# A change to a kernel

A Trainium2 kernel in raw Bass for eight cores. Each change is traced through the code before it is run; then its result is given, and at the end why.

## The inputs

From the reference program:

~~~python
D_MODEL = 1024
BATCH = 4
SEQ = 8192
DEPTH = 4
N_MIXERS = 2
EPS = 1e-6
CHUNK = 128
A_WIDTH = 2 * D_MODEL
A_GROUPS = 8
A_GROUP_DIM = A_WIDTH // A_GROUPS
B_WINDOWS = (2, 4, 8, 16)
B_GROUPS = len(B_WINDOWS)
B_WIDTH = D_MODEL
B_GROUP_DIM = B_WIDTH // B_GROUPS
D_FF = ((8 * D_MODEL + 3 * 256 - 1) // (3 * 256)) * 256
N_A_LAYERS = (DEPTH + 1) // 2
N_B_LAYERS = DEPTH // 2
kernel_name = 'hybrid_gmlp_pool_swiglu_trunk'
def setup_inputs(seed: int = 0) -> dict:
    key = jax.random.key(seed)
    ks = jax.random.split(key, 20)
    f32 = jnp.float32
    d = D_MODEL
    x = jax.random.normal(ks[0], (BATCH, SEQ, d), f32)
    a_w_in = jax.random.normal(ks[1], (N_A_LAYERS, d, 2 * A_WIDTH), f32) * d ** -0.5
    a_ln_g = 1.0 + 0.02 * jax.random.normal(ks[2], (N_A_LAYERS, A_WIDTH), f32)
    a_ln_b = 0.02 * jax.random.normal(ks[3], (N_A_LAYERS, A_WIDTH), f32)
    a_w_s = jnp.tril(jax.random.normal(ks[4], (N_A_LAYERS, A_GROUPS, CHUNK, CHUNK), f32) * CHUNK ** -0.5)
    a_b_s = 1.0 + 0.1 * jax.random.normal(ks[5], (N_A_LAYERS, A_GROUPS, CHUNK), f32)
    a_w_out = jax.random.normal(ks[6], (N_A_LAYERS, A_WIDTH, d), f32) * A_WIDTH ** -0.5
    b_w_in = jax.random.normal(ks[7], (N_B_LAYERS, d, B_WIDTH), f32) * d ** -0.5
    b_w_grp = jax.random.normal(ks[8], (N_B_LAYERS, B_GROUPS, B_GROUP_DIM, B_GROUP_DIM), f32) * B_GROUP_DIM ** -0.5
    b_scale = 1.0 + 0.1 * jax.random.normal(ks[9], (N_B_LAYERS, B_WIDTH), f32)
    b_w_out = jax.random.normal(ks[10], (N_B_LAYERS, B_WIDTH, d), f32) * B_WIDTH ** -0.5
    mix_pre_g = 1.0 + 0.02 * jax.random.normal(ks[11], (DEPTH, d), f32)
    mix_post_g = 1.0 + 0.02 * jax.random.normal(ks[12], (DEPTH, d), f32)
    ffn_pre_g = 1.0 + 0.02 * jax.random.normal(ks[13], (DEPTH, d), f32)
    ffn_post_g = 1.0 + 0.02 * jax.random.normal(ks[14], (DEPTH, d), f32)
    ffn_w_gate = jax.random.normal(ks[15], (DEPTH, d, D_FF), f32) * d ** -0.5
    ffn_w_up = jax.random.normal(ks[16], (DEPTH, d, D_FF), f32) * d ** -0.5
    ffn_w_down = jax.random.normal(ks[17], (DEPTH, D_FF, d), f32) * D_FF ** -0.5
    return {'x': x, 'a_w_in': a_w_in, 'a_ln_g': a_ln_g, 'a_ln_b': a_ln_b,
            'a_w_s': a_w_s, 'a_b_s': a_b_s, 'a_w_out': a_w_out,
            'b_w_in': b_w_in, 'b_w_grp': b_w_grp, 'b_scale': b_scale, 'b_w_out': b_w_out,
            'mix_pre_g': mix_pre_g, 'mix_post_g': mix_post_g,
            'ffn_pre_g': ffn_pre_g, 'ffn_post_g': ffn_post_g,
            'ffn_w_gate': ffn_w_gate, 'ffn_w_up': ffn_w_up, 'ffn_w_down': ffn_w_down}
~~~

## The kernel

This version passes the check below. Parts that the changes do not touch are left out, as marked.

~~~python
import numpy as np
import concourse.bass as bass
import concourse.mybir as mybir
from concourse.bass_utils import run_bass_kernel_spmd
F32 = mybir.dt.float32
BF16 = mybir.dt.bfloat16
I32 = mybir.dt.int32
AF = mybir.ActivationFunctionType
ALU = mybir.AluOpType
AX = mybir.AxisListType
NCORES = 8
D = 1024
KC = 8
T = 512
NCHUNK = 33
SKIP = 31
DFF = 2816
NJ = DFF // 128
NJP = NJ // 2
EPS = 1e-6
MAGIC = float(0x5F3759DF)
GC_LNG, GC_LNB, GC_BSC, GC_N = 0, 32, 64, 80
BASE = 16512
PIECE = 8192
W_BYTES = 135168
DN_OFF = NJP * PIECE
class Op:
    __slots__ = ("eng", "fn", "deps", "sig", "sigidx", "dsem", "dval", "pos", "gidx", "clk", "ckey")
    def __init__(self, eng, fn, dsem=None, dval=0):
# ... lines 30 to 34 left out
        self.dsem = dsem
        self.dval = dval
class Sched:
    ENGS = ("pe", "act", "dve", "pool", "sp")
# ... lines 39 to 44 left out
    def add(self, eng, fn, reads=(), writes=(), dsem=None, after=()):
        if dsem is not None:
            self.dma_count[dsem] = self.dma_count.get(dsem, 0) + 16
            op = Op(eng, fn, dsem, self.dma_count[dsem])
            op.ckey = ("dma", id(dsem))
# ... lines 50 to 56 left out
        deps = {id(d): d for d in after}
        res = self.res
        for k in reads:
            rec = res.get(k)
            if rec is not None and rec[0] is not None:
                deps[id(rec[0])] = rec[0]
        for k in writes:
            rec = res.get(k)
            if rec is not None:
                if rec[0] is not None:
# ... lines 67 to 70 left out
        for d in deps.values():
            if d is op:
                continue
            if d.dsem is None and op.dsem is None and d.eng == eng and eng == "pe":
                continue
            cand.append(d)
        ek = self.eclk[eng]
        cand.sort(key=lambda d: -d.gidx)
        for d in cand:
            if ek.get(d.ckey, 0) >= d.pos:
                continue
            op.deps.append(d)
# ... lines 83 to 88 left out
        rkey = op.ckey if op.dsem is None else (op.ckey, op.pos)
        for k in reads:
            rec = res.get(k)
            if rec is None:
# ... lines 93 to 95 left out
        for k in writes:
            res[k] = [op, {}]
        self.ops[eng].append(op)
        return op
    def emit(self, nc, engsem):
        for e in self.ENGS:
            for op in self.ops[e]:
                for d in op.deps:
                    if d.dsem is None:
                        d.sig = True
        for e in self.ENGS:
            n = 0
            for op in self.ops[e]:
                if op.dsem is None and op.sig:
# ... lines 110 to 112 left out
        def run(eng_name, eng):
            seen = {}
            for op in ops[eng_name]:
                need = {}
                for d in op.deps:
                    if d.dsem is not None:
                        sem, val = d.dsem, d.dval
                    else:
                        sem, val = engsem[d.eng], d.sigidx
                    k = id(sem)
                    if k not in need or need[k][1] < val:
                        need[k] = (sem, val)
                for k, (sem, val) in need.items():
                    if seen.get(k, 0) < val:
                        eng.wait_ge(sem, val)
                        seen[k] = val
                inst = op.fn(eng)
                if op.dsem is not None:
                    inst.then_inc(op.dsem, 16)
                elif op.sig:
                    inst.then_inc(engsem[eng_name], 1)
        with nc.Block() as block:
            @block.tensor
            def _(e):
                run("pe", e)
            @block.scalar
            def _(e):
                run("act", e)
            @block.vector
            def _(e):
                run("dve", e)
            @block.gpsimd
            def _(e):
                run("pool", e)
            @block.sync
            def _(e):
                run("sp", e)
                for sem, cnt in self.dma_count.items():
                    e.wait_ge(sem, cnt)
def split_chunks(n):
# ... lines 153 to 156 left out
    for s in sizes:
        out.append(list(range(c, c + s)))
        c += s
    return out
class Tile_:
    def __init__(self, pidx, kind, layer, i, chunks, last):
        self.pidx, self.kind, self.layer, self.i = pidx, kind, layer, i
        self.chunks, self.last = chunks, last
        self.n = len(chunks) * 128
def build_nc():
    nc = bass.Bass("TRN2", target_bir_lowering=False)
    S = Sched()
    def dram(name, shape, dt=F32, kind="ExternalInput"):
        return nc.dram_tensor(name, list(shape), dt, kind=kind).ap()
    x_in = dram("x_in", [NCHUNK, 128, D])
    y_out = dram("y_out", [NCHUNK, 128, D], kind="ExternalOutput")
    xs = nc.dram_tensor("xs", [NCHUNK, 128, D], F32).ap()
    hs = nc.dram_tensor("hs", [NCHUNK, 128, D], BF16).ap()
    w_gu = dram("w_gu", [4, NJP, 128, 4096])
    w_dn = dram("w_dn", [4, 128, NJ * D])
    w_av = dram("w_av", [2, 4, 128, 4096])
    w_au = dram("w_au", [2, 4, 128, 4096])
# ... lines 179 to 182 left out
    gains = dram("gains", [16, D])
    gvec_d = dram("gvec", [128, GC_N])
    wsT_d = dram("a_w_sT", [2, 128, 1024])
    bs_d = dram("a_b_s", [2, 1024])
    maskT_d = dram("maskT", [128, 128])
# ... lines 188 to 190 left out
    class Buf:
        def __init__(self, name, off, cols, dt):
            self.esz = 2 if dt == BF16 else 4
            self.off = off
            self.cols = cols
            self.t = nc.alloc_sbuf_tensor_at(name, [128, cols], dt, offset=BASE + off)
        def v(self, c0=0, n=None):
            if n is None:
                n = self.cols - c0
            return self.t[:, c0:c0 + n]
        def k(self, c0=0, n=None):
            if n is None:
                n = self.cols - c0
            lo = self.off + c0 * self.esz
            hi = lo + n * self.esz
            return tuple(range(lo // KG, (hi + KG - 1) // KG))
    o = W_BYTES
    NXR, NHB, NST = 4, 2, 8
    XR = [Buf("XR%d" % i, o + i * 4096, 1024, F32) for i in range(NXR)]
    o += NXR * 4096
    HB = [Buf("HB%d" % i, o + i * 2048, 1024, BF16) for i in range(NHB)]
    o += NHB * 2048
    TMP = Buf("TMP", o, 1024, F32)
    MSA = [Buf("MSA%d" % i, o + i * 2048, 512, F32) for i in range(2)]
    o += 4096
    GPRE = Buf("GPRE", o, 1024, F32)
    o += 4096
    GPOST = Buf("GPOST", o, 1024, F32)
    o += 4096
    H = [Buf("H%d" % i, o + i * 8192, 4096, BF16) for i in range(2)]
    o += 16384
    GREG = o
    G = Buf("G", GREG, NJ * T, BF16)
# ... lines 224 to 234 stand in the diff
    IDN = Buf("IDN", o, 128, BF16)
    o += 256
    GV = Buf("GV", o, GC_N, F32)
    o += 512
    LN = Buf("LN", o, 64, F32)
    o += 256
    ST = [Buf("ST%d" % i, o + i * 64, 16, F32) for i in range(NST)]
    o += NST * 64
    assert BASE + o <= 229344, o
    GU = [Buf("GU%d" % i, i * PIECE, 4096, BF16) for i in range(NJP)]
    DN = Buf("DN", DN_OFF, NJ * D, BF16)
    WV = [Buf("WV%d" % i, 16384 + i * PIECE, 4096, BF16) for i in range(4)]
# ... lines 247 to 258 stand in the diff
    WBO = Buf("WBO", 12288, KC * D, BF16)
    PM = Buf("PM", 49152, 3 * 512, BF16)
    WBI = Buf("WBI", 57344, KC * D, BF16)
    W2 = Buf("W2", 73728, KC * D, BF16)
    ps = nc.alloc_psum_tensor("ps", [128, 4096], F32)
    engsem = {e: nc.alloc_semaphore("sem_" + e) for e in ("pe", "act", "dve", "pool")}
    sems = {}
    def sem(name):
        if name not in sems:
# ... lines 268 to 274 stand in the diff
        kw = {}
        if scale is not None:
            kw["scale"] = scale
        if accum is not None:
            kw["accum_out"] = accum
        return S.add("act", lambda e: e.activation(out=out, in_=in_, func=func, **kw), reads, writes)
    def dve(fn, reads, writes):
        return S.add("dve", fn, reads, writes)
    def kb(b, n=1):
# ... lines 284 to 290 stand in the diff
        return b
    def pair():
        if rot["b"] % 2:
            rot["b"] = (rot["b"] + 1) % 8
        b = rot["b"]
        rot["b"] = (b + 2) % 8
        return b
    def stat():
# ... lines 299 to 305 stand in the diff
    tiles = []
    for pidx, (kind, layer) in enumerate(passes):
        cs = split_chunks(NCHUNK)
        for i, c in enumerate(cs):
            tiles.append(Tile_(pidx, kind, layer, i, c, i == len(cs) - 1))
    for i, t in enumerate(tiles):
        t.idx = i
        t.h = H[i % 2]
    first = tiles[0]
    pre_list = [(t, c) for t in tiles for c in t.chunks if t.pidx == 0]
    post_list = [(t, c) for t in tiles for c in t.chunks]
# ... lines 317 to 344 stand in the diff
        dve(lambda e: e.tensor_scalar(out=x, in0=b.v(0, w), scalar1=EPS * 256.0, scalar2=None, op0=ALU.add), ks, ks)
        dve(lambda e: e.tensor_scalar(out=y.bitcast(I32), in0=x.bitcast(I32), scalar1=-0.5, scalar2=MAGIC,
                                      op0=ALU.mult, op1=ALU.add), ks, ks)
        for a in (3.0, 12.0):
            if w == 1:
                dve(lambda e: e.scalar_tensor_tensor(out=c, in0=y, scalar=y, in1=x, op0=ALU.mult, op1=ALU.mult),
                    ks, ks)
            else:
                dve(lambda e: e.tensor_tensor(out=c, in0=y, in1=y, op=ALU.mult), ks, ks)
                dve(lambda e: e.tensor_tensor(out=c, in0=c, in1=x, op=ALU.mult), ks, ks)
            dve(lambda e, a=a: e.scalar_tensor_tensor(out=y, in0=c, scalar=a, in1=y, op0=ALU.subtract,
                                                      op1=ALU.mult, reverse0=True), ks, ks)
    def square(src, keys, junk, s, col):
        return act(junk.v(), src, AF.Square, keys, junk.k() + (("st", s),), scale=0.5, accum=ST[s].v(col, 1))
    def normed(xb, gain, hb, s, col):
        r = ST[s].v(4 + col, 1)
        dve(lambda e: e.scalar_tensor_tensor(out=hb.v(), in0=xb.v(), scalar=r, in1=gain.v(), op0=ALU.mult,
                                             op1=ALU.mult), xb.k() + gain.k() + (("st", s),), hb.k())
    def hcols(t, ci):
        o_ = t.h.v().rearrange("p (k t) -> p k t", k=KC)[:, :, ci * 128:(ci + 1) * 128]
        return o_, tuple(x for k in range(KC) for x in t.h.k(k * T + ci * 128, 128))
    def pre0():
        q = cnt["pre"]
        cnt["pre"] = q + 1
        t, c = pre_list[q]
# ... lines 370 to 376 stand in the diff
            o_, keys = hcols(t, t.chunks.index(c))
            S.add("sp", lambda e: e.dma_start_transpose(out=o_, in_=hb.v()), hb.k(), keys,
                  dsem=sem("tr%d_%d" % (t.idx % 2, t.chunks.index(c))))
        if t is not first:
            xp_load()
        return op, hb
    def tr0(t, ci, hb):
        o_, keys = hcols(t, ci)
        b = single()
        pb = bank(b).bitcast(BF16)
        for k in range(KC):
            p_, i_ = pb[:, k * 128:(k + 1) * 128], hb.v(k * 128, 128)
            S.add("pe", lambda e, p_=p_, i_=i_: e.transpose(p_, i_, IDN.v()), hb.k(k * 128, 128) + IDN.k(), kb(b))
        return act(o_, pb.rearrange("p (k t) -> p k t", k=KC), AF.Copy, kb(b), keys)
    hq = []
    def hload(i):
        if i - 1 < len(tiles):
            hall(tiles[i - 1])
        if i < len(tiles) and tiles[i].pidx > 0:
            for ci in range(len(tiles[i].chunks)):
                hq.append((tiles[i], ci))
    def hone():
# ... lines 399 to 406 stand in the diff
        if hq and hq[0][0].idx <= last["t"] + 1:
            hone()
    def hall(t):
        while hq and hq[0][0] is t:
            hone()
    pending = []
    def finish(s, col, hb, i):
        q, t, c = pending.pop(0)
        xb = XR[q % NXR]
        if t.pidx < npass - 1:
            normed(xb, GPRE, hb, s, col)
            dma("sp", "hs%d" % i, hs[c], hb.v(), hb.k(), (("hs", c),))
        xr_load()
        if q + 1 < len(post_list) and post_list[q + 1][0].pidx != t.pidx and t.pidx + 2 < npass:
            load_gain(GPRE, "gpre", gain_row(t.pidx + 2, False))
    def flush():
        if not pending:
            return
# ... lines 425 to 433 stand in the diff
        t, c = post_list[q]
# ... lines 435 to 444 stand in the diff
                                             op1=ALU.mult), kb(b, 2) + GPOST.k() + (("st", s),), TMP.k())
        dve(lambda e: e.tensor_tensor(out=xb.v(), in0=TMP.v(), in1=xb.v(), op=ALU.add), TMP.k() + xb.k(), xb.k())
        if t.pidx == npass - 1:
            dma("sp", "st%d" % (q % NXR), y_out[c], xb.v(), xb.k(), ())
# ... lines 449 to 472 stand in the diff
        wload("bi%d" % q, WBI, q * 4096, 4096, w_bi[j][:, q * 4096:(q + 1) * 4096])
    def ld_bo(j, q):
        wload("bo%d" % q, WBO, q * 4096, 4096, w_bo[j][:, q * 4096:(q + 1) * 4096])
    def ld_b(j, jp):
        if jp == 0:
            dma("sp", "wgf", WGF.v(), w_bg[j], (), WGF.k())
        elif jp in (4, 5):
            ld_bo(j, jp - 4)
        elif jp == 7:
            wload("pm", PM, 0, 1536, pm_d)
        elif jp in (8, 9):
            ld_bi(j, jp - 8)
    def ld_ws(j):
        dma("sp", "ws", WSA[j].v(), wsT_d[j], (), WSA[j].k())
        dma("sp", "mask", MASK.v(), maskT_d, (), MASK.k())
    def ld_bs(j):
        dma("sp", "bs", BSB.v(), bs_d[j].partition_broadcast(128), (), BSB.k())
    def next_pass(t):
        return passes[t.pidx + 1] if t.pidx + 1 < npass else None
    def project(lhs, lkeys, nk, rhs, rkeys):
        b = pair()
        for k in range(nk):
            for hf in range(2):
                last["pe"] = mm(bank(b + hf), lhs(k), rhs(k, hf), k == 0, k == nk - 1, lkeys(k) + rkeys(k, hf), kb(b + hf))
        return b
    def run_deferred():
        if deferred:
            deferred.pop(0)()
    def run_todo(op):
        if todo:
# ... lines 503 to 513 stand in the diff
            b = pair()
            for hf in range(2):
                for k in range(KC):
                    c0 = hf * 2048 + k * 256 + jj * 128
                    pe = mm(bank(b + hf, n), GU[jp].v(c0, 128), h.v(k * T, n), k == 0, k == KC - 1,
                            GU[jp].k(c0, 128) + h.k(k * T, n), kb(b + hf))
            act(SG.v(0, n), bank(b, n), AF.Silu, kb(b), SG.k(0, n))
            o_, a_, s_ = G.v(j * T, n), bank(b + 1, n), SG.v(0, n)
            dve(lambda e, o_=o_, a_=a_, s_=s_: e.tensor_tensor(out=o_, in0=a_, in1=s_, op=ALU.mult),
                kb(b + 1) + SG.k(0, n), G.k(j * T, n))
            if np_ is not None and jj == 1:
# ... lines 525 to 530 stand in the diff
                    ld_b(np_[1] // 2, jp)
            if jn == 2 and not deferred:
                flush()
            if jn % 2 == 1:
# ... lines 535 to 548 stand in the diff
            in1=MASK.v().unsqueeze(1).broadcast_to([128, 8, 128]), op=ALU.mult), WSA[j].k() + MASK.k(), WSM.k())
    def setup_bias(j):
        b = pair()
        for hf in range(2):
            mm(bank(b + hf), ONE.v(), WSM.v(hf * 512, 512), True, True, ONE.k() + WSM.k(hf * 512, 512), kb(b + hf))
        for fc in range(16):
            g = fc // 2
            dve(lambda e, fc=fc, g=g: e.scalar_tensor_tensor(
                out=BIAS.v(fc * 128, 128), in0=ps[:, b * 512 + g * 128:b * 512 + (g + 1) * 128],
                scalar=GV.v(GC_LNB + j * 16 + fc, 1), in1=BSB.v(g * 128, 128), op0=ALU.mult, op1=ALU.add),
                kb(b, 2) + GV.k() + BSB.k(g * 128, 128), BIAS.k(fc * 128, 128))
    def ln_v(lo, hi):
        n = hi - lo
        kr = tuple(("ln", i) for ci in range(lo, hi) for i in (4 * ci, 4 * ci + 1, 4 * ci + 2, 4 * ci + 3, 16 + ci))
        ks = tuple(("lnc", ci) for ci in range(lo, hi))
        def c(i):
            return LN.v(i + lo, n)
        def op(fn, reads=()):
            dve(fn, ks + reads, ks)
        op(lambda e: e.tensor_reduce(out=c(20), in_=LN.v(4 * lo, 4 * n).rearrange("p (c v) -> p c v", v=4),
                                     axis=AX.X, op=ALU.add), kr)
        op(lambda e: e.tensor_scalar(out=c(20), in0=c(20), scalar1=1.0 / 2048.0, scalar2=None, op0=ALU.mult))
        op(lambda e: e.scalar_tensor_tensor(out=c(24), in0=c(20), scalar=256.0, in1=c(20), op0=ALU.mult,
                                            op1=ALU.mult))
        op(lambda e: e.scalar_tensor_tensor(out=c(28), in0=c(16), scalar=256.0 / 2048.0, in1=c(24), op0=ALU.mult,
                                            op1=ALU.subtract), kr)
        op(lambda e: e.tensor_scalar(out=c(28), in0=c(28), scalar1=0.0, scalar2=EPS * 256.0, op0=ALU.max,
                                     op1=ALU.add))
        op(lambda e: e.tensor_scalar(out=c(32).bitcast(I32), in0=c(28).bitcast(I32), scalar1=-0.5, scalar2=MAGIC,
                                     op0=ALU.mult, op1=ALU.add))
        for a in (3.0, 12.0):
            op(lambda e: e.tensor_tensor(out=c(36), in0=c(32), in1=c(32), op=ALU.mult))
            op(lambda e: e.tensor_tensor(out=c(36), in0=c(36), in1=c(28), op=ALU.mult))
# ... lines 582 to 586 left out
                V[i].k() + ks, V[i].k())
    def out_a(t, ci):
        return project(lambda k: U.v(k * T + ci * 128, 128), lambda k: U.k(k * T + ci * 128, 128), 16,
                       lambda k, hf: WO.v(k * D + hf * 512, 512), lambda k, hf: WO.k(k * D + hf * 512, 512))
    def tile_a(t, prev):
        last["t"] = t.idx
        j, n, h = t.layer // 2, t.n, t.h
        nch = len(t.chunks)
        np_ = next_pass(t) if t.last else None
        npre = len(tiles[t.idx + 1].chunks) if t.pidx == 0 and not t.last else 0
        hall(t)
        if t.i == 0 and t.idx:
            setup_ws(j)
        def v_block(ci, vb):
            b = single()
            for k in range(KC):
                mm(bank(b), h.v(k * T + ci * 128, 128), WV[vb].v(k * 512, 512), k == 0, k == KC - 1,
                   h.k(k * T + ci * 128, 128) + WV[vb].k(k * 512, 512), kb(b))
            return act(V[ci].v(vb * 512, 512), bank(b), AF.Gelu, kb(b),
                       V[ci].k(vb * 512, 512) + (("ln", ci * 4 + vb),), accum=LN.v(ci * 4 + vb, 1))
        def v_square(ci):
            act(JV.v(), V[ci].v(), AF.Square, V[ci].k(), JV.k() + (("ln", 16 + ci),), accum=LN.v(16 + ci, 1))
        if t.idx == 0:
            hb = [pre0()[1]]
            for vb in range(4):
                for ci in range(nch):
                    if vb == 0:
                        if ci > 0 and ci + 1 < nch:
                            hb.append(pre0()[1])
                        tr0(t, ci, hb[ci])
                        if ci == 0:
                            hb.append(pre0()[1])
# ... lines 619 to 640 stand in the diff
                if t.idx == 1 and ci < nch - 1:
                    want = max(0, ci - 1)
                while done < want:
                    b = out_a(prev, done)
                    done += 1
                    if done == want:
                        if ci == nch - 2:
                            ln_v(0, nch - 1)
# ... lines 649 to 662 stand in the diff
            for ci in range(nch):
                mm(bank(b)[:, ci * 128:(ci + 1) * 128], V[ci].v(fc * 128, 128), WSM.v(g * 128, 128), True, True,
                   V[ci].k(fc * 128, 128) + WSM.k(g * 128, 128), kb(b))
            m = MSA[fc % 3]
            o3 = m.v(0, n).rearrange("p (c t) -> p c t", c=nch)
            a3 = bank(b, n).rearrange("p (c t) -> p c t", c=nch)
            b3 = BIAS.v(fc * 128, 128).unsqueeze(1).broadcast_to([128, nch, 128])
            dve(lambda e: e.scalar_tensor_tensor(out=o3, in0=a3, scalar=GV.v(GC_LNG + j * 16 + fc, 1), in1=b3,
                                                 op0=ALU.mult, op1=ALU.add),
                kb(b) + GV.k() + BIAS.k(fc * 128, 128), m.k(0, n))
            u = U.v(fc * T, n)
            dve(lambda e: e.tensor_tensor(out=u, in0=m.v(0, n), in1=u, op=ALU.mult),
                m.k(0, n) + U.k(fc * T, n), U.k(fc * T, n))
        hb1 = []
        lag = 8 if t.i == 0 else 3
        nsp = 0
        for fc in range(16):
            ub, uq = divmod(fc, 4)
            b = single()
            for k in range(KC):
                c0 = k * 512 + uq * 128
                mm(bank(b, n), WU[ub].v(c0, 128), h.v(k * T, n), k == 0, k == KC - 1,
                   WU[ub].k(c0, 128) + h.k(k * T, n), kb(b))
            op = act(U.v(fc * T, n), bank(b, n), AF.Gelu, kb(b), U.k(fc * T, n))
            while nsp <= fc - lag or (nsp < fc and nsp < 16 - (15 - fc) * 2 - 2):
                sp(nsp)
# ... lines 689 to 715 stand in the diff
            deferred.append(lambda ci=ci: last_out(ci))
    def setup_g(j):
        for g in range(4):
            for eb in range(2):
                c0 = (g * 2 + eb) * 256
                dve(lambda e, c0=c0, g=g, eb=eb: e.tensor_scalar(
                    out=WGT.v(c0, 256), in0=WGF.v(c0, 256), scalar1=GV.v(GC_BSC + j * 8 + g * 2 + eb, 1),
                    scalar2=None, op0=ALU.mult), WGF.k(c0, 256) + GV.k(), WGT.k(c0, 256))
    def setup_w2():
        for d in range(8):
            g, db = divmod(d, 2)
            b = pair()
            for eb in range(2):
                c0 = (g * 2 + eb) * 256 + db * 128
                for hf in range(2):
                    r0 = (g * 2 + eb) * D + hf * 512
                    mm(bank(b + hf), WGT.v(c0, 128), WBO.v(r0, 512), eb == 0, eb == 1,
                       WGT.k(c0, 128) + WBO.k(r0, 512), kb(b + hf))
            o_, i_ = W2.v(d * D, D), bank(b, 1024)
            if d % 2:
                act(o_, i_, AF.Copy, kb(b, 2), W2.k(d * D, D))
            else:
                dve(lambda e, o_=o_, i_=i_: e.tensor_copy(out=o_, in_=i_), kb(b, 2), W2.k(d * D, D))
    def out_b(c):
        pl = PL[c % NP]
        return project(lambda k: pl.v(k * 128, 128), lambda k: pl.k(k * 128, 128), KC,
                       lambda k, hf: W2.v(k * D + hf * 512, 512), lambda k, hf: W2.k(k * D + hf * 512, 512))
    def tile_b(t):
        last["t"] = t.idx
        j, h = t.layer // 2, t.h
# ... lines 746 to 754 stand in the diff
                for hf in range(2):
                    mm(bank(b + hf), h.v(k * T + ci * 128, 128), WBI.v(k * D + hf * 512, 512), k == 0, k == KC - 1,
                       h.k(k * T + ci * 128, 128) + WBI.k(k * D + hf * 512, 512), kb(b + hf))
# ... lines 758 to 770 stand in the diff
            pc, pp = P[c % NP], P[(c - 1) % NP]
            for fc in range(8):
                g = fc // 2
                o_ = ps[:, b * 512 + fc * 128:b * 512 + (fc + 1) * 128]
                mm(o_, pc.v(fc * 128, 128), PM.v(pm + g * 128, 128), True, c == 0,
                   pc.k(fc * 128, 128) + PM.k(), kb(b + fc // 4))
                if c > 0:
                    mm(o_, pp.v(fc * 128, 128), PM.v(512 + g * 128, 128), False, True,
                       pp.k(fc * 128, 128) + PM.k(), kb(b + fc // 4))
            act(PL[c % NP].v(), bank(b, 1024), AF.Copy, kb(b, 2), PL[c % NP].k())
# ... lines 781 to 815 stand in the diff
            tile_a(t, prev)
        elif t.kind == "F":
            tile_f(t)
        else:
            tile_b(t)
    flush()
    S.emit(nc, engsem)
    return nc
def _host_consts():
    s = np.arange(128)[:, None]
    t = np.arange(128)[None, :]
    maskT = (s <= t).astype(np.float32)
    wins = (2, 4, 8, 16)
    pm = np.zeros((3, 128, 4, 128), np.float32)
    for g, w in enumerate(wins):
        band = ((s <= t) & (s > t - w)).astype(np.float32)
        pm[0, :, g, :] = band / w - np.eye(128, dtype=np.float32)
        bandp = ((s - 128) > (t - w)).astype(np.float32)
        pm[1, :, g, :] = bandp / w
        cnt = np.minimum(t + 1, w).astype(np.float32)
        pm[2, :, g, :] = band / cnt - np.eye(128, dtype=np.float32)
    return maskT, pm.reshape(3, 128, 512)
def _cols(v):
    return np.ascontiguousarray(v.reshape(-1, 128).T)
def _rows(w, n):
    return np.ascontiguousarray(w.reshape(n, 128, -1).transpose(1, 0, 2)).reshape(128, -1)
_NC_CACHE = {}
def _get_nc():
    if "nc" not in _NC_CACHE:
        _NC_CACHE["nc"] = build_nc()
    return _NC_CACHE["nc"]
def _make_in_maps(x, a_w_in, a_ln_g, a_ln_b, a_w_s, a_b_s, a_w_out, b_w_in, b_w_grp, b_scale, b_w_out,
# ... lines 848 to 850 left out
    gv = np.zeros((128, GC_N), f)
    for j in range(2):
        gv[:, GC_LNG + j * 16:GC_LNG + j * 16 + 16] = _cols(np.asarray(a_ln_g[j], f))
        gv[:, GC_LNB + j * 16:GC_LNB + j * 16 + 16] = _cols(np.asarray(a_ln_b[j], f))
        gv[:, GC_BSC + j * 8:GC_BSC + j * 8 + 8] = _cols(np.asarray(b_scale[j], f))
    gains = np.concatenate([np.asarray(a, f) for a in (mix_pre_g, mix_post_g, ffn_pre_g, ffn_post_g)], 0)
    wsT = np.ascontiguousarray(np.transpose(np.asarray(a_w_s, f), (0, 3, 1, 2))).reshape(2, 128, 1024)
    bs = np.ascontiguousarray(np.asarray(a_b_s, f)).reshape(2, 1024)
    gu = np.stack([np.asarray(ffn_w_gate, f).reshape(4, KC, 128, NJP, 256),
                   np.asarray(ffn_w_up, f).reshape(4, KC, 128, NJP, 256)], 0)
    w_gu = np.ascontiguousarray(gu.transpose(1, 4, 3, 0, 2, 5)).reshape(4, NJP, 128, 4096)
    w_dn = np.stack([_rows(np.asarray(ffn_w_down[l], f), NJ) for l in range(4)])
    ain = np.asarray(a_w_in, f).reshape(2, KC, 128, 8, 512).transpose(0, 3, 2, 1, 4)
    w_au = np.ascontiguousarray(ain[:, 0:4]).reshape(2, 4, 128, 4096)
    w_av = np.ascontiguousarray(ain[:, 4:8]).reshape(2, 4, 128, 4096)
# ... lines 866 to 870 left out
    shared = {"w_gu": w_gu, "w_dn": w_dn, "w_av": w_av, "w_au": w_au, "w_ao": w_ao, "w_bi": w_bi, "w_bo": w_bo,
              "w_bg": w_bg, "gains": gains, "gvec": gv, "a_w_sT": wsT, "a_b_s": bs, "maskT": maskT,
# ... lines 873 to 877 left out
    for core in range(NCORES):
# ... lines 879 to 882 left out
        m["x_in"] = xw.reshape(NCHUNK, 128, D)
        m["poolm"] = pms[half]
        in_maps.append(m)
    return in_maps
def kernel(**inputs):
    inputs = {k: np.asarray(v) for k, v in inputs.items()}
    x = inputs["x"].astype(np.float32, copy=False)
    B, Sq, _ = x.shape
    in_maps = _make_in_maps(**inputs)
    nc = _get_nc()
    res = run_bass_kernel_spmd(nc, in_maps, core_ids=list(range(NCORES)))
    out = np.empty((B, Sq, D), np.float32)
# ... lines 895 to 900 left out
~~~

## The check

Each version is built for the chip and then run in the instruction-level simulator with its race detector on. The run must end, and the outputs must be finite and agree with the reference within bounds. A version can fail by a data race, a semaphore race, a deadlock, NaN or inf, wrong values, a read of memory that it has not written, or a refusal by the build. The simulator fills memory that was never written with NaN and refuses most reads of bytes that still belong to an earlier tile.

## Change 1, to the kernel above

~~~diff
--- before.py
+++ after.py
@@ -224,11 +224,11 @@
     SG = Buf("SG", GREG + 24576, 512, F32)
     XP = [Buf("XP%d" % i, GREG + i * 4096, 1024, F32) for i in range(2)]
     U = Buf("U", GREG + 8192, 16 * T, BF16)
-    BSB = Buf("BSB", GREG + 12288, 1024, F32)
     MSA.append(Buf("MSA2", GREG + 24576, 512, F32))
     NP = 3
     PL = [Buf("PL%d" % i, GREG + 12288 + i * 2048, 1024, BF16) for i in range(NP)]
     P = [Buf("P%d" % i, GREG + 12288 + (NP + i) * 2048, 1024, BF16) for i in range(NP)]
+    HBX = HB + [Buf("HB%d" % i, GREG + 10240 - 2048 * (i - 2), 1024, BF16) for i in range(2, 5)]
     o += 26624
     ONE = Buf("ONE", o, 128, BF16)
     o += 256
@@ -247,12 +247,14 @@
     WU = [Buf("WU%d" % i, 49152 + i * PIECE, 4096, BF16) for i in range(4)]
     WO = Buf("WO", 81920, 16 * D, BF16)
     BIAS = Buf("BIAS", 0, 2048, F32)
+    BSB = Buf("BSB", 4096, 1024, F32)
     WSM = Buf("WSM", 8192, 1024, BF16)
     WSA = [Buf("WSA%d" % i, b, 1024, F32) for i, b in enumerate((GREG + 16384, 10240))]
     GP0 = Buf("GP0", 10240, 1024, F32)
     MASK = Buf("MASK", 14336, 128, F32)
     V = [Buf("V%d" % i, 114688 + i * 4096, 2048, BF16) for i in range(4)]
     JV = Buf("JV", 131072, 2048, BF16)
+    JK = Buf("JK", 131072, 1024, BF16)
     IDF = Buf("IDF", 131072, 128, F32)
     WGF = Buf("WGF", 0, 2048, F32)
     WGT = Buf("WGT", 8192, 2048, BF16)
@@ -268,7 +270,7 @@
             sems[name] = nc.alloc_semaphore("s_" + name)
         return sems[name]
     def dma(q, name, out, in_, reads, writes, after=()):
-        S.add(q, lambda e: e.dma_start(out=out, in_=in_), reads, writes, dsem=sem(name), after=after)
+        return S.add(q, lambda e: e.dma_start(out=out, in_=in_), reads, writes, dsem=sem(name), after=after)
     def mm(out, lhsT, rhs, start, stop, reads, writes):
         return S.add("pe", lambda e: e.matmul(out, lhsT=lhsT, rhs=rhs, start=start, stop=stop), reads, writes)
     def act(out, in_, func, reads, writes, scale=None, accum=None):
@@ -284,7 +286,7 @@
         return tuple(("ps", b + i) for i in range(n))
     def bank(b, n=512):
         return ps[:, b * 512:b * 512 + n]
-    rot = {"b": 0, "st": 0, "hb": 0}
+    rot = {"b": 0, "st": 0, "hb": 0, "nhb": NHB}
     def single():
         b = rot["b"]
         rot["b"] = (b + 1) % 8
@@ -299,7 +301,7 @@
         rot["st"] = (rot["st"] + 1) % NST
         return rot["st"]
     def hbuf():
-        rot["hb"] = (rot["hb"] + 1) % NHB
+        rot["hb"] = (rot["hb"] + 1) % rot["nhb"]
         return rot["hb"]
     passes = [("A", 0), ("F", 0), ("B", 1), ("F", 1), ("A", 2), ("F", 2), ("B", 3), ("F", 3)]
     npass = len(passes)
@@ -317,28 +319,27 @@
     def gain_row(pidx, post):
         kind, layer = passes[pidx][0], passes[pidx][1]
         return (8 if kind == "F" else 0) + (4 if post else 0) + layer
-    def load_gain(buf, name, r):
-        dma("sp", name, buf.v(), gains[r].partition_broadcast(128), (), buf.k())
-    last = {"pe": None, "t": 0}
+    def load_gain(buf, name, r, after=()):
+        dma("sp", name, buf.v(), gains[r].partition_broadcast(128), (), buf.k(), after)
+    last = {"pe": None, "t": 0, "tr": None, "wl": None}
     cnt = {"xp": len(first.chunks), "xr": 0, "pre": 0, "post": 0}
-    def xp_load():
+    def xp_load(after=()):
         q = cnt["xp"]
         if q >= len(pre_list):
             return
         cnt["xp"] = q + 1
         b = XP[q % 2]
-        dma("sp", "xp%d" % (q % 2), b.v(), x_in[pre_list[q][1]], (), b.k())
-    def xr_load():
+        dma("sp", "xp%d" % (q % 2), b.v(), x_in[pre_list[q][1]], (), b.k(), after)
+    def xr_load(after=()):
         q = cnt["xr"]
         if q >= len(post_list):
-            return
+            return None
         cnt["xr"] = q + 1
         t, c = post_list[q]
         b = XR[q % NXR]
         if t.pidx == 0:
-            dma("sp", "xr%d" % (q % NXR), b.v(), x_in[c], (), b.k())
-        else:
-            dma("sp", "xr%d" % (q % NXR), b.v(), xs[c], (("xs", c),), b.k())
+            return dma("sp", "xr%d" % (q % NXR), b.v(), x_in[c], (), b.k(), after)
+        return dma("sp", "xr%d" % (q % NXR), b.v(), xs[c], (("xs", c),), b.k(), after)
     def rstd(s, w):
         b, ks = ST[s], (("st", s),)
         x, y, c = b.v(2, w), b.v(4, w), b.v(6, w)
@@ -370,7 +371,7 @@
         xb = XR[q] if t is first else XP[q % 2]
         hb = HB[hbuf()]
         s = stat()
-        op = square(xb.v(), xb.k(), hb, s, 0)
+        op = square(xb.v(), xb.k(), hb if t is first else JK, s, 0)
         rstd(s, 1)
         normed(xb, GP0, hb, s, 0)
         if t.idx > 1:
@@ -399,8 +400,9 @@
         t, ci = hq.pop(0)
         o_, keys = hcols(t, ci)
         in_ = hs[t.chunks[ci]]
-        S.add("sp", lambda e: e.dma_start_transpose(out=o_, in_=in_), (("hs", t.chunks[ci]),), keys,
-              dsem=sem("hl%d_%d" % (t.idx % 2, ci)))
+        last["tr"] = S.add("sp", lambda e: e.dma_start_transpose(out=o_, in_=in_), (("hs", t.chunks[ci]),), keys,
+                           dsem=sem("hl%d_%d" % (t.idx % 2, ci)),
+                           after=[last["wl"]] if last["wl"] is not None else [])
     def hstep():
         if hq:
             hone()
@@ -425,9 +427,9 @@
         q, t, c = pending[0]
         s, i = stat(), hbuf()
         if t.pidx < npass - 1:
-            square(XR[q % NXR].v(), XR[q % NXR].k(), HB[i], s, 0)
+            square(XR[q % NXR].v(), XR[q % NXR].k(), JK if t.kind == "A" and not t.last else HBX[i], s, 0)
             rstd(s, 1)
-        finish(s, 0, HB[i], i)
+        finish(s, 0, HBX[i], i)
     def post(b):
         q = cnt["post"]
         cnt["post"] = q + 1
@@ -435,10 +437,11 @@
         xb, s, i = XR[q % NXR], stat(), hbuf()
         pv = bank(b, 1024)
         two = bool(pending) and pending[0][1].pidx < npass - 1
-        square(pv, kb(b, 2), HB[i], s, 0)
+        jk = JK if t.kind == "A" else HBX[i]
+        square(pv, kb(b, 2), jk, s, 0)
         if two:
             o_ = XR[pending[0][0] % NXR]
-            square(o_.v(), o_.k(), HB[i], s, 1)
+            square(o_.v(), o_.k(), jk, s, 1)
         rstd(s, 2 if two else 1)
         r = ST[s].v(4, 1)
         dve(lambda e: e.scalar_tensor_tensor(out=TMP.v(), in0=pv, scalar=r, in1=GPOST.v(), op0=ALU.mult,
@@ -449,24 +452,27 @@
         else:
             dma("sp", "st%d" % (q % NXR), xs[c], xb.v(), xb.k(), (("xs", c),))
         if pending:
-            finish(s, 1, HB[i], i)
+            finish(s, 1, HBX[i], i)
         if q + 1 < len(post_list) and post_list[q + 1][0].pidx != t.pidx:
             load_gain(GPOST, "gpost", gain_row(t.pidx + 1, True))
         pending.append((q, t, c))
-        hstep()
+        if t.kind != "B" and not (t.kind == "A" and t.last):
+            hstep()
     deferred = []
     todo = []
     def wload(name, buf, c0, n, ap, after=()):
-        dma("pool", name, buf.v(c0, n), ap, (), buf.k(c0, n), after)
+        after = list(after) + ([last["tr"]] if last["tr"] is not None else [])
+        last["wl"] = dma("pool", name, buf.v(c0, n), ap, (), buf.k(c0, n), after)
+        return last["wl"]
     def ld_gu(l, jp, after=()):
-        wload("gu%d" % jp, GU[jp], 0, 4096, w_gu[l, jp], after)
+        return wload("gu%d" % jp, GU[jp], 0, 4096, w_gu[l, jp], after)
     def ld_dn(l, q, after=()):
         n = min(4096, NJ * D - q * 4096)
         wload("dn%d" % q, DN, q * 4096, n, w_dn[l][:, q * 4096:q * 4096 + n], after)
     def ld_v(j, q, after=()):
-        wload("av%d" % q, WV[q], 0, 4096, w_av[j, q], after)
+        return wload("av%d" % q, WV[q], 0, 4096, w_av[j, q], after)
     def ld_u(j, q, after=()):
-        wload("au%d" % q, WU[q], 0, 4096, w_au[j, q], after)
+        return wload("au%d" % q, WU[q], 0, 4096, w_au[j, q], after)
     def ld_o(j, q, after=()):
         wload("ao%d" % q, WO, q * 4096, 4096, w_ao[j][:, q * 4096:(q + 1) * 4096], after)
     def ld_bi(j, q):
@@ -503,11 +509,12 @@
             todo.pop(0)([op])
     def tile_f(t):
         last["t"] = t.idx
+        rot["nhb"] = NHB
         l, n, h = t.layer, t.n, t.h
         np_ = next_pass(t) if t.last else None
         order = list(range(NJ))
         if t.i == 0 and passes[t.pidx - 1][0] == "A":
-            order = list(range(4, 8)) + list(range(0, 4)) + list(range(8, NJ))
+            order = list(range(4, 20)) + list(range(0, 4)) + list(range(20, NJ))
         hall(t)
         for jn, j in enumerate(order):
             jp, jj = divmod(j, 2)
@@ -525,6 +532,7 @@
                 if np_[0] == "A":
                     if jp == 1:
                         ld_ws(np_[1] // 2)
+                        ld_bs(np_[1] // 2)
                     elif 2 <= jp < 6:
                         ld_v(np_[1] // 2, jp - 2)
                 else:
@@ -535,14 +543,15 @@
                 run_todo(pe)
                 run_deferred()
         hload(t.idx + 2)
+        if np_ is not None and np_[0] == "A":
+            hall(tiles[t.idx + 2])
         for ci in range(len(t.chunks)):
             b = project(lambda k: G.v(k * T + ci * 128, 128), lambda k: G.k(k * T + ci * 128, 128), NJ,
                         lambda k, hf: DN.v(k * D + hf * 512, 512), lambda k, hf: DN.k(k * D + hf * 512, 512))
-            if np_ is not None and np_[0] == "A" and ci < 3:
-                ld_u(np_[1] // 2, ci, [last["pe"]])
+            if np_ is not None and np_[0] == "A":
+                for q in range(4 * ci // 3, min(4, 4 * (ci + 1) // 3)):
+                    ld_u(np_[1] // 2, q, [last["pe"]])
             post(b)
-        if np_ is not None and np_[0] == "A":
-            ld_bs(np_[1] // 2)
     def setup_ws(j):
         dve(lambda e: e.tensor_tensor(
             out=WSM.v().rearrange("p (g t) -> p g t", g=8), in0=WSA[j].v().rearrange("p (g t) -> p g t", g=8),
@@ -619,22 +628,23 @@
                     op = v_block(ci, vb)
                     if vb == 3:
                         v_square(ci)
-                first_loads(vb, [op])
-                ld_u(0, vb, [op])
             setup_ws(j)
             setup_bias(j)
             ln_v(0, nch)
         else:
             npl = len(prev.chunks) if prev is not None else 0
             done = 0
+            share = {0: (0,) * nch, 3: (1, 2) + (0,) * (nch - 2), 4: (1, 2, 1) + (0,) * (nch - 3)}[npre]
+            if t.idx == 1:
+                share = (0, 0, 2, 2)
             for ci in range(nch):
                 for vb in range(4):
                     op = v_block(ci, vb)
                 v_square(ci)
-                if ci == 0 and prev is None:
-                    flush()
-                    ld_u(j, 3, [op])
-                    hall(tiles[t.idx + 1])
+                if prev is None:
+                    ld_o(j, ci, [op])
+                    if ci == 0:
+                        flush()
                 if ci == 1 and t.i == 0:
                     setup_bias(j)
                 want = ((ci + 1) * npl) // nch
@@ -649,14 +659,13 @@
                         elif ci == nch - 1:
                             ln_v(nch - 1, nch)
                     post(b)
-                if ci < npre:
+                for _ in range(share[ci]):
                     pre0()
-            for _ in range(nch, npre):
-                pre0()
             if prev is None:
                 ln_v(0, nch)
         if np_ is not None:
-            ld_gu(np_[1], 2)
+            for q in range(2, 6):
+                ld_gu(np_[1], q)
         def sp(fc):
             g = fc // 2
             b = single()
@@ -689,27 +698,30 @@
                 nsp += 1
             if fc == 2 and prev is not None:
                 flush()
-            if t.idx == 0 and fc in (4, 7, 10, 13):
+            if t.idx == 0 and fc in (5, 8, 11, 14):
                 hb1.append(pre0()[1])
-            if t.idx == 0 and fc in (6, 9, 12, 15):
-                tr0(tiles[1], (fc - 6) // 3, hb1[(fc - 6) // 3])
-            if t.i == 0 and fc % 4 == 3:
-                ld_o(j, fc // 4, [op])
-            if np_ is not None and fc in (3, 7, 11):
-                ld_gu(np_[1], 3 + fc // 4, [op])
+            if t.idx == 0 and fc in (8, 11, 14):
+                tr0(tiles[1], (fc - 8) // 3, hb1[(fc - 8) // 3])
+            if np_ is not None and fc % 4 == 3:
+                ld_gu(np_[1], 6 + fc // 4)
         while nsp < 16:
             sp(nsp)
             nsp += 1
+        if t.idx == 0:
+            tr0(tiles[1], 3, hb1[3])
         hload(t.idx + 2)
         if np_ is None:
             return
-        for q in range(2):
+        for q in (3, 4):
+            ld_dn(np_[1], q)
+        for q in (0, 1):
             ld_gu(np_[1], q)
-        todo.extend([lambda a: ld_gu(np_[1], 6, a), lambda a: (ld_gu(np_[1], 7, a), ld_dn(np_[1], 3, a)),
-                     lambda a: ld_gu(np_[1], 8, a), lambda a: (ld_gu(np_[1], 9, a), ld_dn(np_[1], 4, a))])
-        todo.append(lambda a: ld_gu(np_[1], 10, a))
-        for q in (0, 5, 1, 2):
-            todo.append(lambda a, q=q: ld_dn(np_[1], q, a))
+        ld_dn(np_[1], 5)
+        def rest(a):
+            ld_gu(np_[1], 10, a)
+            for q in range(3):
+                ld_dn(np_[1], q)
+        todo.extend([lambda a: None] * nch + [rest])
         def last_out(ci):
             post(out_a(t, ci))
         for ci in range(nch):
@@ -746,9 +758,10 @@
         np_ = next_pass(t)
         hall(t)
         if t.i == 0:
+            rot["nhb"] = len(HBX)
             setup_g(j)
+            wl.extend([lambda a, q=q: ld_dn(np_[1], q, a) for q in range(3)])
             wl.extend([lambda a, q=q: ld_gu(np_[1], q, a) for q in range(6)])
-            wl.extend([lambda a, q=q: ld_dn(np_[1], q, a) for q in range(6)])
         for ci, c in enumerate(t.chunks):
             b = pair()
             for k in range(KC):
@@ -758,13 +771,18 @@
             op = act(P[c % NP].v(), bank(b, 1024), AF.Copy, kb(b, 2), P[c % NP].k())
             if ci == len(t.chunks) - 1:
                 hload(t.idx + 2)
+                if t.last:
+                    for q in (7, 8):
+                        ld_gu(np_[1], q)
             if c == 0:
                 flush()
             elif c == 1:
                 setup_w2()
             if c > 0:
                 post(out_b(c - 1))
-            if wl and c % 5 in (2, 4):
+            if ci == 0:
+                hall(tiles[t.idx + 1])
+            if wl and (ci == 1 or c == 2):
                 wl.pop(0)([op])
             b = pair()
             pm = 1024 if c == 0 else 0
@@ -781,35 +799,41 @@
         if not t.last:
             return
         deferred.append(lambda c=c: post(out_b(c)))
+        ld_gu(np_[1], 6)
         todo.append(lambda a: None)
-        for q in range(6, 11):
-            todo.append(lambda a, q=q: ld_gu(np_[1], q, a))
+        def rest(a):
+            for q in (9, 10):
+                ld_gu(np_[1], q, a)
+            for q in (3, 4, 5):
+                ld_dn(np_[1], q, a)
+        todo.append(rest)
     wl = []
-    def first_loads(vb, after):
-        if vb == 0:
-            dma("sp", "ws", WSA[0].v(), wsT_d[0], (), WSA[0].k(), after)
-            dma("sp", "mask", MASK.v(), maskT_d, (), MASK.k())
-            dma("sp", "gv", GV.v(), gvec_d, (), GV.k())
-        elif vb == 1:
-            dma("sp", "bs", BSB.v(), bs_d[0].partition_broadcast(128), (), BSB.k(), after)
-        elif vb == 2:
-            for _ in range(2):
-                xp_load()
-        else:
-            load_gain(GPOST, "gpost", gain_row(0, True))
-            load_gain(GPRE, "gpre", gain_row(1, False))
+    def first_loads(after, us):
+        dma("sp", "ws", WSA[0].v(), wsT_d[0], (), WSA[0].k(), after)
+        dma("sp", "mask", MASK.v(), maskT_d, (), MASK.k())
+        dma("sp", "gv", GV.v(), gvec_d, (), GV.k())
+        ld_bs(0)
+        for _ in range(2):
+            xp_load([us[0]])
+        load_gain(GPOST, "gpost", gain_row(0, True), [us[2]])
+        load_gain(GPRE, "gpre", gain_row(1, False), [us[3]])
     dve(lambda e: e.memset(ONE.v(), 1.0), (), ONE.k())
     act(JV.v(1024, 1), ONE.v(0, 1), AF.Square, ONE.k(), JV.k(1024, 1))
     xr_load()
     load_gain(GP0, "gp0", gain_row(0, False))
     dma("sp", "idn", IDF.v(), ident_d, (), IDF.k())
     dve(lambda e: e.tensor_copy(out=IDN.v(), in_=IDF.v()), IDF.k(), IDN.k())
-    for _ in range(NXR - 1):
-        xr_load()
+    gate = xr_load()
     for hf in range(2):
-        wload("av0h%d" % hf, WV[0], hf * 2048, 2048, w_av[0, 0][:, hf * 2048:(hf + 1) * 2048])
+        op = wload("av0h%d" % hf, WV[0], hf * 2048, 2048, w_av[0, 0][:, hf * 2048:(hf + 1) * 2048], [gate])
+    for _ in range(2):
+        xr_load([op])
     for q in range(1, 4):
-        ld_v(0, q)
+        op = ld_v(0, q)
+    first_loads([op], [ld_u(0, q) for q in range(4)])
+    for q in range(4):
+        ld_o(0, q)
+    last["wl"] = None
     for t in tiles:
         prev = tiles[t.idx - 1] if t.i > 0 else None
         if t.kind == "A":
~~~

### Trace

1. The diff, hunk by hunk.
 - BSB moves from `GREG + 12288` to byte 4096. HBX adds three buffers at GREG+10240, +8192 and +6144. JK (1024 BF16) is new at 131072.
 - `dma`, `wload`, `ld_gu`, `ld_v`, `ld_u` and `xr_load` return their op. `last` gains "tr" and "wl".
 - `hbuf` rotates over `rot["nhb"]`.
 - Junk outputs of `square` go to JK or HBX in `pre0`, `flush` and `post`. `hone` and `wload` wait on each other's last DMA.
 - `tile_f` gets a new order after an A pass, earlier `ld_bs` and four `ld_u`.
 - `tile_a` moves `ld_o`, `pre0`, `tr0`, `ld_gu` and `ld_dn`, and adds `rest`.
 - `tile_b` widens `nhb` and reorders weight loads. The prologue is rewritten with `first_loads`.

2. BSB inside BIAS. BIAS covers bytes 0 to 8192 and BSB covers 4096 to 8192. Does `setup_bias` overwrite a row before using it?
 - Trip fc=0 writes 0..512 and reads BSB group 0 at 4096.
 - Trip fc=8 writes 4096..4608, which is group 0, last read at fc=1, and reads group 4 at 6144.
 - Trip fc=14 writes 7168..7680, group 6, last read at fc=13.
 - Trip fc=15 reads group 7 at 7680..8192 and writes those same bytes in place, element for element.
 Each group is dead, or is the instruction's own aligned input, when it is overwritten.

3. `ld_bs` in `tile_f` runs at jp=1, jj=1 of the pass's last tile, where the printed order is `list(range(NJ))` unless `t.i == 0`. GU0 (0..8192) has had its last matmul by j=1, so byte 4096 is free in program order. The key ranges make the DMA wait for those reads. In the first pass `ld_bs(0)` is in `first_loads`, ahead of `setup_bias`. This closes.

4. HBX. In `tile_b` `nhb` becomes 5, and buffers 2 to 4 occupy GREG+6144..12288. PL and P start at GREG+12288 and XP belongs to pass 0, so no B-pass buffer overlaps them. The earlier G reads share keys with them. `tile_f` resets `nhb` to 2 before it runs deferred posts, so `hbuf` then yields 0 or 1, and `pre0` runs only in pass 0, before `nhb` is raised, so its `HB[hbuf()]` never sees index 2. The semaphores hs0 to hs4 are one per buffer. This closes.

5. Can the mutual waits of `hone` and `wload` deadlock? Each `after` names an op already added, and engines issue in the order of addition, so every edge points backward. There is no cycle.

6. Weight loads at the end of B. gu7 and gu8 cover 57344..73728, which is WBI, and are issued after the last WBI matmul. gu6 (49152..57344) covers PM and comes after the loop. `rest` in `tile_b` loads gu9 and gu10 over W2 (73728..90112). The first todo is empty, the deferred `out_b` runs at jn=1, and `rest` runs at jn=3. W2 is dead by then.

7. `tile_f` after A: the order is 4..19, 0..3, 20, 21. GU2 to GU9 come first and are loaded in `tile_a`. `todo` holds nch empty entries, then `rest` with gu10, at jn = 2·nch+1, at most 9. GU10 is first read at jn=20, so program order is right.

8. Tile 0 transposes with two HB buffers. The first `pre0` is at fc=5 and the second at fc=8. `tr0` for index 0 is at fc=8, and the third `pre0` at fc=11 reuses that first buffer, already read. `tr0` for index 1 at fc=11 precedes the `pre0` at fc=14, and the last `tr0` follows the loop. The rotation closes.

9. JK against its neighbours. JK is 131072..133120, inside JV (131072..135168). IDF is copied to IDN before any JK write. Does anything else live there? DN starts at DN_OFF = 11·8192 = 90112 and is 22·1024·2 = 45056 bytes, so it ends at 135168. Piece q=5 starts at element 20480, byte 90112+40960 = 131072. JK is therefore exactly DN elements 20480..21504, the row block k=20.

10. When is piece 5 loaded, relative to JK's writers? At the end of the last A tile the added line `ld_dn(np_[1], 5)` is issued. After that come `deferred.append(lambda ci=ci: last_out(ci))` entries, and `last_out` is `post(out_a(t, ci))`. They run later, inside the next `tile_f`, through `run_deferred` at jn=1, 3, and so on. In `post`, `t, c = post_list[q]` is the chunk's own tile, so t is the last A tile with kind "A". Then `jk = JK if t.kind == "A" else HBX[i]` picks JK. The first statement, `square(pv, kb(b, 2), jk, s, 0)`, writes 1024 BF16 values to 131072..133120.

11. Could something exclude this? `flush` tests `t.kind == "A" and not t.last`; `post` has no such test. A later reload would repair the block, but `rest` loads gu10 and dn 0, 1, 2 only, and pieces 3, 4, 5 have no other issue before the down projection. The keys of DN piece 5 and JK overlap, so the ACT write waits for the DMA and the later matmul waits for the ACT write. The overwrite is fully ordered and no race is reported.

12. Effect. The down projection of F tiles runs k over 22 blocks. At k=20 its `rhs` is `DN.v(20*D + hf*512, 512)`, now holding (0.5·pv)² rounded to BF16 from the last deferred chunk. Those values are finite, non-negative and the same kind of number on every partition, where the weights have size about 2816^-0.5 = 0.019. Every tile of F passes 1 and 5 uses the same resident DN, so every token gets 128 wrong rows of weight. `post` normalises the sum but does not remove it. The old code put the junk in HB, which DN does not cover.

13. Weighing. Steps 2 to 8 closed. The fault of steps 9 to 12 occurs on every schedule, since program order fixes load, overwrite, read. It raises no race, no hang and no unwritten read, and gives finite numbers. The forecast is outputs that differ from the reference beyond the bounds.

Verdict before the run: it gives wrong values (chance of passing: 4 in 100).

### Result

The version read memory that it had not written, or went out of bounds.

~~~text
RuntimeError: Attempt to read data for sbuf tensor U_60 (id: 23) accessed memory that's potentially conflicting with
  - G_56 (line 196, 
~~~

## Trying a fix

The message says that a read through U met bytes that G now holds; it is cut after `G_56 (line 196`. `G.v(j * T, n)` starts at GREG+1024·j, and U covers GREG+8192 to GREG+24576, so every j from 8 writes over U. After an A pass `last_out` reads U at jn=1, 3, 5 and, with four chunks, 7. The old order wrote j=8 at jn=8. The changed `order` reaches it at jn=4, before chunk 2 is read; step 7 counted only weight loads. The repair keeps j=0..7 first: GU0 and GU1 are already issued before `tile_f`, so only that line goes back. Moving U or all the deferred work would be larger. The fault of steps 9 to 12 lies behind it: `post` needs `flush`'s `not t.last` test, so that JK stays off DN piece 5.

~~~diff
--- before.py
+++ after.py
@@ -438,5 +438,5 @@
         pv = bank(b, 1024)
         two = bool(pending) and pending[0][1].pidx < npass - 1
-        jk = JK if t.kind == "A" else HBX[i]
+        jk = JK if t.kind == "A" and not t.last else HBX[i]
         square(pv, kb(b, 2), jk, s, 0)
         if two:
@@ -515,5 +515,5 @@
         order = list(range(NJ))
         if t.i == 0 and passes[t.pidx - 1][0] == "A":
-            order = list(range(4, 20)) + list(range(0, 4)) + list(range(20, NJ))
+            order = list(range(4, 8)) + list(range(0, 4)) + list(range(8, NJ))
         hall(t)
         for jn, j in enumerate(order):
~~~

The first eight trips write `G` only in GREG to GREG+8192, and up to four deferred reads of U end at jn=7, before j=8. GU10 is issued by jn=9 and read at jn=20. The deferred posts put their junk in HB, since `tile_f` sets `nhb` to 2, and DN piece 5 survives. No space is added. The remaining risk is a fault in the later B or F passes, which the failing run likely never reached. Chance of passing: 80 in 100.

The patched version passed the check.

The pass bears out both patched lines together; neither was tested alone, and the patched version was not run on a chip. The patch cures the overlap of `U` and `G` without adding a wait. It gives up the new order after an A pass, so GU0 is first read at jn=4 again, not jn=16, and it gives up JK as junk space for the last A tile's posts. The rest of the change stays.

## Why change 1 failed

The deciding rule comes from the code and from the check's refusal of bytes that belong to another buffer: where two buffers share bytes, keys order the accesses only as the program adds them, and do not keep a value for a reader added later. Before the change, eight trips on rows below U protected the deferred reads.

The same rule covers the second fault, whose read of DN the run never reached: JK shares bytes with DN piece 5, so nothing may write JK between that load and the down projection. The old code put this junk in HB, outside DN.

A chip would be harmed by the first fault too: the shared keys make the matmul wait for the G write, so it reads SwiGLU products in place of U. That follows from the code; not run.

The trace in hindsight. Step 7 went wrong. It tested the new order only against GU loads ("GU10 is first read at jn=20, so program order is right") and never against the bytes that `G.v(j * T, n)` writes. Step 10 even noted the deferred outputs at jn=1, 3 and on. Setting the two `Buf` lines of U and G side by side would have exposed the overlap.

The JK fault of steps 9 to 11 is real in the code, but the read of DN that would expose it comes later than the stop. The patched version removes it with `and not t.last`. Its outcome was misjudged in steps 12 and 13, and step 13 also counts step 7 among those that closed: reading DN after a write as JK would likely be refused like the U read, not give finite values; not run. Step 12 also missed that, with `two` true, a second `square(o_.v(), o_.k(), jk, s, 1)` overwrites JK, so the last contents are squares of the residual.

To carry over. When a loop that writes an aliased buffer is reordered, list the bytes each trip writes against every deferred reader still queued. Weight-load timing alone does not clear the order.
